# A change to a kernel

A Trainium2 kernel in raw Bass. Each change is traced through the code before it is run; then its result is given, and at the end why.

## The inputs

From the reference program:

~~~python
D_MODEL = 1024
BATCH = 1
SEQ = 512
DEPTH = 1
DEC_BATCH = 8
DEC_SEQ = 1
PAST_LEN = 4096
PAGE_SIZE = 128
D_A = D_MODEL
H_A = 8
DK_A = D_A // H_A
DV_A = D_A // H_A
D_B = D_MODEL
P_B = 64
H_B = D_B // P_B
N_STATE = 128
G_B = 2
CONV_W = 4
D_CONV_A = 2 * D_A
D_CONV_B = D_B + 2 * G_B * N_STATE
D_MIX = D_A + D_B
SPLIT_SIZES = (D_A, D_A, D_A, D_A, H_A, H_A, D_B, D_CONV_B, H_B)
D_PROJ = sum(SPLIT_SIZES)
CHUNK = 128
PEER_HEADS = 8
N_KEYS = 128
N_EXPERTS = N_KEYS * N_KEYS
D_KEY = 256
PEER_TOPK = 16
PEER_BLOCK = 256
EPS = 1e-6
kernel_name = 'hymba_mlstm_ssd_peer_step'
~~~

The reference program's inputs, by name, type and shape:

~~~text
x_prompt: float32 [1, 512, 1024]
x_sample: float32 [8, 1, 1024]
c_prompt: float32 [1, 1024]
c_sample: float32 [8, 1024]
state_mlstm_c: float32 [1, 8, 8, 128, 128]
state_mlstm_n: float32 [1, 8, 8, 128]
state_mlstm_m: float32 [1, 8, 8]
state_mlstm_conv: float32 [1, 8, 3, 2048]
state_ssm: float32 [1, 8, 16, 64, 128]
state_ssm_conv: float32 [1, 8, 3, 1536]
w_ada: float32 [1, 1024, 6144]
b_ada: float32 [1, 6144]
norm1_g: float32 [1, 1024]
norm2_g: float32 [1, 1024]
w_in: float32 [1, 1024, 6688]
mlstm_gate_b: float32 [1, 2, 8]
conv_a_w: float32 [1, 4, 2048]
conv_a_b: float32 [1, 2048]
mlstm_norm_g: float32 [1, 1024]
conv_b_w: float32 [1, 4, 1536]
conv_b_b: float32 [1, 1536]
dt_bias: float32 [1, 16]
a_log: float32 [1, 16]
d_skip: float32 [1, 16]
ssm_norm_g: float32 [1, 1024]
w_out: float32 [1, 2048, 1024]
peer_w_query: float32 [1, 1024, 2048]
peer_sub_keys: float32 [1, 2, 128, 128]
peer_u: float32 [1, 16384, 1024]
peer_v: float32 [1, 16384, 1024]
final_norm_g: float32 [1024]
~~~

## The kernel

This version passes the check below. Parts that the changes do not touch are left out, as marked.

~~~python
from contextlib import ExitStack
import concourse.bass as bass
from concourse import mybir
F32 = mybir.dt.float32
F32R = mybir.dt.float32r
BF16 = mybir.dt.bfloat16
U32 = mybir.dt.uint32
ALU = mybir.AluOpType
ACT = mybir.ActivationFunctionType
AX_X = mybir.AxisListType.X
P = 128
D = 1024
KD = D // P
T = 512
B = 8
N = T + B
HN = N // 2
# ... lines 18 to 24 left out
NQ, NK, NV, NO, NZ, NX = 0, 8, 16, 24, 32, 40
SLOTS = 52
IG0, Z0, DT0 = 4096, 4112, 6672
PH = 8
NKEY = 128
TOPK = 16
EPS = 1e-6
# ... lines 32 to 39 left out
        self.engine, self.sem, self.n = engine, sem, 0
# ... lines 41 to 44 left out
class Phase(ExitStack):
# ... lines 46 to 49 left out
    def sem(self, name):
        self.semaphores.append(self.nc.alloc_semaphore(name=name))
        return self.semaphores[-1]
# ... lines 53 to 56 left out
class Area:
    def __init__(self, nc, ctx, name, size):
        self.nc, self.name, self.views = nc, name, 0
        self.offset = -(-nc.sbuf_base // 32) * 32
        ctx.enter_context(nc.sbuf_tensor(name, [P, size], F32))
def carve(area, at, shape, dt=F32):
# ... lines 63 to 65 left out
def halves(t):
    return t.rearrange("p (a n) -> p a n", a=2)
def bcast(ap, dim, n):
    return ap.unsqueeze(dim).to_broadcast(ap.shape[:dim] + (n,) + ap.shape[dim:])
class Modulation:
    GROUPS = 4
    def __init__(self, nc, S, cols):
        self.nc, self.S, self.cols = nc, S, cols
    def multiply(self, row_bank, w):
        per = KD // self.GROUPS
# ... lines 76 to 85 left out
        at = slice(first, first + n)
        return self.nc.vector.tensor_tensor(self.S.mod[:, at, :], bank[:, 0:9 * n].rearrange("p (c s) -> p c s", s=9),
                                            bcast(self.S.vec[:, V_BADA + first:V_BADA + first + n], 2, 9), ALU.add)
class Setup:
    BLOCKS = 4
    AT_X, AT_ROWS, AT_MROWS = 16384, 20480, 21760
    def __init__(self, nc, A, S, ctx, banks, pairs, XH, XL, x_dram):
        sem = ctx.sem
        self.nc, self.A, self.S, self.XH, self.XL, self.x_dram = nc, A, S, XH, XL, x_dram
# ... lines 95 to 97 left out
        self.rows = view(self.AT_ROWS, (P, 10, P))
        self.mrows = [view(self.AT_MROWS + 512 * i, (P, 512)) for i in range(2)]
        assert self.AT_MROWS + 1024 <= (SLOTS - KD) * N
        self.hT = S.proj[:, SLOTS - KD:SLOTS, :]
        self.sums = pairs[1]
        self.ps = [banks[2], banks[3], pairs[0][:, 0, :], banks[0], banks[1], pairs[0][:, 1, :], pairs[1][:, 0, :], pairs[1][:, 1, :]]
# ... lines 104 to 137 left out
        for tile, at, src in self.loads:
# ... lines 139 to 145 left out
        A, S = self.A, self.S
# ... lines 147 to 150 left out
        for at, col, n in ((0, IG0, 8), (32, IG0 + 8, 8), (64, DT0, 16)):
# ... lines 152 to 158 left out
        nc, S = self.nc, self.S
# ... lines 160 to 168 left out
    def vector(self, dve, own):
        nc, S, ps, V = self.nc, self.S, self.ps, self.nc.vector
# ... lines 171 to 203 left out
        sample = self.hT[:, :, T:N]
        own(V.tensor_tensor(sample, sample, S.gs[:, :, 1:9], ALU.mult))
        V.tensor_tensor(sample, sample, S.mod[:, 0:KD, 1:9], ALU.add).then_inc(self.modded, 1)
        def shift(k):
            dve.wait_ge(self.x_high, 1 + min(k, 1) + k)
            h = self.hT[:, k, 0:T]
            V.tensor_scalar(h, h, S.gs[:, k, 0:1], S.mod[:, k, 0:1], ALU.mult, ALU.add).then_inc(self.shifted, 1)
# ... lines 211 to 219 left out
        nc, S, A = self.nc, self.S, self.nc.scalar.activation
# ... lines 221 to 237 left out
        S, A = self.S, self.nc.scalar.activation
# ... lines 239 to 250 left out
    def tensor(self, pe):
        nc, S, ps = self.nc, self.S, self.ps
# ... lines 253 to 290 left out
class Gates:
    def __init__(self, nc, S, R, O, ctx, spare, tail, banks):
        sem = ctx.sem
        self.nc, self.S, self.R, self.O, self.at = nc, S, R, O, 0
# ... lines 295 to 323 left out
        for at in (0, 32):
# ... lines 325 to 328 left out
        nc, S, R = self.nc, self.S, self.R
# ... lines 330 to 341 left out
        nc, S, R = self.nc, self.S, self.R
# ... lines 343 to 365 left out
        S, R, v = self.S, self.R, self.nc.vector
# ... lines 367 to 434 left out
class Ssd:
    HG = 4
    SUBS = H_B // HG
    def __init__(self, nc, S, R, O, ctx, at, banks, z_in):
        sem = ctx.sem
        self.nc, self.S, self.R, self.O, self.z_in = nc, S, R, O, z_in
# ... lines 441 to 454 left out
        self.a, self.cb, self.py, self.px = banks
        self.m = {n: sem(n + "_ssd") for n in ("bc_in", "bc_out", "x_in", "x_out", "spread", "xs", "exps", "weighed", "y_in", "y_out", "inter_in", "state", "inter_out",
                                                "t_in", "t_out", "so_in", "so_ready", "o_done")}
        self.tok = lambda slot, c: S.proj[:, slot, c * L:(c + 1) * L]
    def tensor(self, pe, s, k):
        nc, S, m, HG = self.nc, self.S, self.m, self.HG
        tok, g = self.tok, s // 2
# ... lines 462 to 534 left out
        S, m, V, HG = self.S, self.m, self.nc.vector, self.HG
# ... lines 536 to 567 left out
        S, m = self.S, self.m
# ... lines 569 to 591 left out
        S, m, V, HG = self.S, self.m, self.nc.vector, self.HG
# ... lines 593 to 609 left out
def front_phase(nc, A, S, R, O, XH, XL, x_dram):
    per = 2
# ... lines 612 to 625 left out
    before = lambda n, act: sum(1 for i in range(n) if on_act[i] == act)
# ... lines 627 to 631 left out
    with Phase(nc) as ctx:
        sb = lambda n, s, d=F32: ctx.enter_context(nc.sbuf_tensor(f"{n}_in", s, d))
        wb = [sb(f"wb{i}", [P, KD, cols]) for i in range(2)]
        wH = [sb(f"wH{i}", [P, KD, P], F32R) for i in range(2)]
        wL = [sb(f"wL{i}", [P, KD, P], F32R) for i in range(2)]
        y = sb("y", [P, 2, T])
        ps = [ctx.enter_context(nc.psum_tensor(f"ps{i}_in", [P, 2, 512], F32)) for i in range(2)]
        banks = [ctx.enter_context(nc.psum_tensor(f"bank{i}_in", [P, 512], F32)) for i in range(4)]
        w_in = [ctx.sem(f"w_in{i}_in") for i in range(2)]
        high, low, product, by_act, by_dve, own_s, convd, used = (ctx.sem(f"{n}_in") for n in ("high", "low", "product", "by_act", "by_dve", "dve_own", "convd", "used"))
# ... lines 642 to 671 left out
        def _(act):
            own = Chain(act, G.act_own)
            def move_high(n):
                if n % per == 0:
                    act.wait_ge(w_in[n // per % 2], 16 * (n // (2 * per) + 1))
                if n >= 2:
                    act.wait_ge(product, n - 1)
                nc.scalar.activation(wH[n % 2][:, :, :], wb[n // per % 2][:, :, n % per * P:(n % per + 1) * P], ACT.Identity).then_inc(high, 1)
# ... lines 680 to 740 left out
        def _(pe):
            B0.tensor(pe)
            pe.wait_ge(low, 1)
            for k in range(KD):
                pe.wait_ge(B0.x_low, k + 1)
                for h in range(2):
                    tok = slice(h * HN, (h + 1) * HN)
# ... lines 748 to 754 left out
            for n in range(1, len(chunks)):
# ... lines 756 to 758 left out
                for h in range(2):
                    tok = slice(h * HN, (h + 1) * HN)
# ... lines 761 to 816 left out
def mlstm_phase(nc, A, S, R, O):
    with Phase(nc) as ctx:
        sem = ctx.sem
        sb = lambda n, s: ctx.enter_context(nc.sbuf_tensor(n, s, F32))
# ... lines 821 to 830 left out
        bank = lambda n: ctx.enter_context(nc.psum_tensor(n, [P, 512], F32))
        qk, st = ([bank(f"{n}{i}_ml") for i in range(2)] for n in ("qk", "st"))
        trk, trv, mb, pm = (bank(n + "_ml") for n in ("trk", "trv", "mb", "pm"))
        MOD0, MODS, AHEAD = 16, 32, 4
# ... lines 835 to 938 left out
        def _(act):
# ... lines 940 to 948 left out
            def exponentials(h):
                act.wait_ge(xs, h + 1)
                nc.scalar.activation(E[h % 2][:, :, :], X[h % 2][:, :, :], ACT.Exp, scale=-1.0).then_inc(exps, 1)
            def modulation(c):
# ... lines 953 to 955 left out
                nc.scalar.activation(mrows[c % 2][:, :], row_bank, ACT.Copy).then_inc(mrows_out, 1)
            def high(h):
                act.wait_ge(hmoved, h + 1)
                nc.scalar.activation(prompt(R.aH, h), S.proj[:, NQ + h, 0:T], ACT.Copy).then_inc(a_high, 1)
# ... lines 960 to 964 left out
            def root(g):
                act.wait_ge(scored_var, g + 1)
                own(nc.scalar.activation(pair(var, g), pair(var, g), ACT.Ln))
                nc.scalar.activation(pair(var, g), pair(var, g), ACT.Exp, scale=-0.5).then_inc(rooted, 1)
            def tail_row(g):
# ... lines 970 to 972 left out
                nc.scalar.activation(tail[g], tail_bank[g % 4][0:11, :], ACT.Copy).then_inc(rowed, 1)
# ... lines 974 to 976 left out
            for h in range(H_A):
# ... lines 978 to 980 left out
                for c in range(NC):
                    n = NC * h + c
                    if c:
# ... lines 984 to 986 left out
                        nc.scalar.activation(ti[n % 2][:, :], st[n % 2][:, 130:130 + V1], ACT.Copy, scale=col(c, 1, h)).then_inc(scaled_i, 1)
# ... lines 988 to 996 left out
                if h >= 6:
                    act.wait_ge(turned, H_A)
                    for k in range(4 * (h - 6), 4 * (h - 6) + 4):
                        nc.scalar.activation(prompt(R.zH, k), S.proj[:, NZ + k, 0:T], ACT.Copy).then_inc(z_high, 1)
# ... lines 1001 to 1008 left out
            for v in range(2):
                nc.scalar.activation(R.wH[v], R.raw[0][:, :, v * P:(v + 1) * P].rearrange("p (a b) n -> p a b n", a=2), ACT.Copy).then_inc(w_high, 1)
# ... lines 1011 to 1016 left out
        def _(pool):
            own = Chain(pool, conv_own)
            v = nc.gpsimd
            def scale(f):
                pool.wait_ge(factor, f // 2 + 1)
                v.tensor_tensor(head(f), head(f), bcast(var[:, :, f], 2, P), ALU.mult).then_inc(normed, 1)
            def low(h):
                pool.wait_ge(a_high, h + 1)
                v.tensor_tensor(prompt(R.aL, h), S.proj[:, NQ + h, 0:T], prompt(R.aH, h).bitcast(F32), ALU.subtract).then_inc(a_low, 1)
# ... lines 1026 to 1038 left out
            for k in range(4):
                pool.wait_ge(z_high, k + 1)
                v.tensor_tensor(prompt(R.zL, k), S.proj[:, NZ + k, 0:T], prompt(R.zH, k).bitcast(F32), ALU.subtract).then_inc(z_low, 1)
            scale(4)
            scale(5)
            for k in range(4, KD):
                pool.wait_ge(z_high, k + 1)
                v.tensor_tensor(prompt(R.zL, k), S.proj[:, NZ + k, 0:T], prompt(R.zH, k).bitcast(F32), ALU.subtract).then_inc(z_low, 1)
# ... lines 1047 to 1058 left out
        def _(dve):
# ... lines 1060 to 1082 left out
            def centre(f):
                own(V.reduce_sum(mean[:, :, f], head(f), AX_X))
                own(V.tensor_scalar(mean[:, :, f], mean[:, :, f], 1.0 / P, None, ALU.mult))
                V.tensor_tensor(head(f), head(f), bcast(mean[:, :, f], 2, P), ALU.subtract).then_inc(centred, 1)
# ... lines 1087 to 1089 left out
            def scaled_variance(g):
# ... lines 1091 to 1093 left out
                V.tensor_scalar(pair(var, g), pair(var, g), 1.0 / P, EPS, ALU.mult, ALU.add).then_inc(scored_var, 1)
# ... lines 1095 to 1146 left out
            M.keep(pm, MOD0, MODS)
# ... lines 1148 to 1151 left out
        def _(sp):
            for key, old in (("conva", A["state_mlstm_conv"]), ("convb", A["state_ssm_conv"])):
                sp.dma_start(O["s_" + key][0, :, 0:2, :], old[0, :, 1:3, :]).then_inc(conv_out, 16)
            for c in range(MODS):
                if c >= AHEAD:
                    sp.wait_ge(m_product, c - AHEAD + 1)
                sp.dma_start(wm[c % AHEAD], wa[:, :, (MOD0 + c) * P:(MOD0 + c + 1) * P]).then_inc(wm_in[c % AHEAD], 16)
            for w, loaded in enumerate((w_first, w_second)):
                sp.wait_ge(m_product, MODS - 2 + 2 * w)
                sp.dma_start(R.raw[w], R.w_out_tile(w)).then_inc(loaded, 16)
# ... lines 1162 to 1170 left out
            sp.wait_ge(conv_out, 16 * 16)
            sp.wait_ge(o_done, 32)
            sp.wait_ge(w_first, 16)
            sp.wait_ge(w_second, 16)
def out_phase(nc, A, S, R, O, x_dram):
# ... lines 1176 to 1181 stand in the diff
    NUMERATOR = {4 + 2 * u: u for u in range(NU)}
    STORE = {5 + 2 * u: u for u in range(NU)}
    STORE.update({at_spread[B + SQ * u + SQ - 1] + 1: NU + u for u in range(NU)})
    DECAY = {max(at_spread[SQ * u] - (4 if u < NU else 2), -1 - (u == 0)): u for u in range(2 * NU)}
    LOAD_STATE = {7 + 2 * u: NU + u for u in range(NU)}
# ... lines 1187 to 1189 left out
    with Phase(nc) as ctx:
        sem = ctx.sem
        sb = lambda n, s, d=F32: ctx.enter_context(nc.sbuf_tensor(n, s, d))
        raw, wH, wL = R.raw, R.wH, R.wL
        wide = [carve(R.wstage, 2048 * i, (P, 2, D)) for i in range(2)]
        tile_of = lambda w: st[w - 10][:, :, :, :].rearrange("p b h n -> p b (h n)") if 10 <= w < 14 else wide[w % 2]
        ba, bb = sb("ba_out", [P, H_A, 28]), sb("bb_out", [P, H_B, 21])
        pick = sb("pick_out", [SPLIT, H_B], F32R)
        st = [sb(f"state{i}", [P, SQ, 8, P]) for i in range(BUFS)]
        vrow = sb("vrow", [SPLIT, D], F32R)
        brow = sb("brow", [SPLIT, 512], F32R)
        wk, qn, nd, hh, t1, t2 = (sb(f"{n}_sm", [P, B, H_A]) for n in ("wk", "qn", "nd", "hh", "t1", "t2"))
# ... lines 1202 to 1210 stand in the diff
        pr = pv[1]
        ph = ctx.enter_context(nc.psum_tensor("ph_sm", [P, 512], F32))
        pm = ctx.enter_context(nc.psum_tensor("pm_sm", [P, 512], F32))
        m = {n: sem(n + "_sm") for n in ("zeroed", "highs", "gathered", "decayed", "in0", "in1", "in2", "in3", "turned", "rows", "spread", "updated", "read", "unit", "qn_in", "den_in", "num_in",
                                         "mean_in", "meant", "sq_in", "var_in", "var_out", "rooted", "n_in", "n_out", "o_done0", "o_done1", "o_done2", "o_done3", "o_done", "dve_own", "act_own")}
        e = {n: sem(n + "_out") for n in ("high", "low", "product", "evicted", "homes", "x_in", "z_sq", "z_sum", "z_scaled", "z_rooted", "samples", "s_product", "s_rows", "s_turned",
                                          "squared", "added", "x_sum", "x_scaled")}
        w_in = [sem(f"w_in{i}_out") for i in range(2)]
        wide_in = [sem(f"wide_in{i}_out") for i in range(8)]
# ... lines 1220 to 1228 left out
        sample_of = lambda k: S.proj[:, (NQ + k if k < KD else NZ + k - KD), T:N]
        @block.sync
        def _(sp):
            def load_w(w):
                if 3 <= w < 10:
                    sp.wait_ge(e["low"], 2 * (w - 2))
# ... lines 1235 to 1238 left out
                if w < 8:
                    sp.dma_start(raw[w % 2], R.w_out_tile(w)).then_inc(w_in[w % 2], 16)
                else:
                    sp.dma_start(tile_of(w), wv[:, 2 * (w - 8):2 * (w - 7), :]).then_inc(wide_in[w - 8], 16)
# ... lines 1243 to 1253 left out
            sp.dma_start(S.xT.rearrange("p k n -> p (k n)"), x_dram).then_inc(e["x_in"], 16)
# ... lines 1255 to 1268 left out
        def _(pool):
            def move_low(v):
                pool.wait_ge(e["high"], v - 1)
                blocked = lambda t: t.rearrange("p (a b) n -> p a b n", a=2)
                nc.gpsimd.tensor_tensor(wL[v % 2], blocked(raw[v // 2 % 2][:, :, v % 2 * P:(v % 2 + 1) * P]), wH[v % 2].bitcast(F32), ALU.subtract).then_inc(e["low"], 1)
# ... lines 1274 to 1296 left out
        def _(pe):
# ... lines 1298 to 1302 left out
            def products(t):
                v = t // 2
                q, half, c = v // 4, v // 2 % 2, v % 2
                xH, xL = ((R.aH, R.aL), (R.zH, R.zL))[half]
                if t % 2 == 0:
                    if v >= 2:
                        pe.wait_ge(e["low"], v - 1)
                    if half == 0 and q:
                        pe.wait_ge(e["evicted"], 2 * (q - 1) + c + 1)
                if t in NUMERATOR:
                    pe.wait_ge(m["unit"], NUMERATOR[t] + 1)
                for k in range(4 * (t % 2), 4 * (t % 2) + 4):
                    for p, (a, b) in enumerate(((wH, xH), (wH, xL), (wL, xH))):
                        mm = nc.tensor.matmul(po[c][:, :], a[v % 2][:, k // 4, k % 4, :], b[:, k, 0:T],
                                              start=(half == 0 and k == 0 and p == 0), stop=(half == 1 and k == KD - 1 and p == 2))
                        if t in NUMERATOR and p < 2:
                            numerator(NUMERATOR[t], 4 * (k % 4) + 2 * p)
                if t % 2:
                    mm.then_inc(e["product"], 1)
            def spread(s):
                b = s % B
                if s == 0:
                    pe.wait_ge(m["rows"], 1)
# ... lines 1326 to 1328 left out
                if s < B:
                    for j in range(2):
                        mm = nc.tensor.matmul(pv[s % 2][:, j, :], pick[:, b:b + 1].to_broadcast((SPLIT, P)), vrow[:, j * 512:(j + 1) * 512], start=True, stop=True)
                else:
                    mm = nc.tensor.matmul(pv[s % 2][:, 0, :], pick[:, b:b + 1].to_broadcast((SPLIT, P)), brow[:, :], start=True, stop=True)
                mm.then_inc(m["spread"], 1)
            def numerator(u, i):
                for i in (i, i + 1):
                    b, h = SQ * u + i // H_A, i % H_A
                    mm = nc.tensor.matmul(pm[:, b * H_A + h:b * H_A + h + 1], st[u][:, b % SQ, h, :], S.proj[:, NQ + h, T + b:T + b + 1],
# ... lines 1339 to 1342 left out
            for t in range(HALVES):
                products(t)
                if t in SPREAD:
                    spread(SPREAD[t])
                if t == T_DEN:
                    pe.wait_ge(m["qn_in"], 1)
                    nc.tensor.matmul(pm[:, 64:128], S.ones[:, :], flat(qn[:, :, :]), start=True, stop=True).then_inc(m["den_in"], 1)
                    nc.tensor.transpose(ph[0:64, 0:P], S.n0[:, :], S.ident[:, :]).then_inc(m["n_in"], 1)
                if t == T_MEAN:
                    pe.wait_ge(m["mean_in"], 1)
                    nc.tensor.matmul(pm[:, 128:192], S.ones[:, :], flat(hh[:, :, :]), start=True, stop=True).then_inc(m["meant"], 1)
                if t == T_VAR:
                    pe.wait_ge(m["sq_in"], 1)
                    nc.tensor.matmul(pm[:, 192:256], S.ones[:, :], flat(t1[:, :, :]), start=True, stop=True).then_inc(m["var_in"], 1)
                if t == T_YS + 2:
                    pe.wait_ge(e["z_sq"], 1)
                    for k in range(KD):
                        mm = nc.tensor.matmul(pm[:, 256:256 + B], S.ones[:, :], xd[:, k, :], start=(k == 0), stop=(k == KD - 1))
                    mm.then_inc(e["z_sum"], 1)
            pe.wait_ge(e["samples"], 1)
            for w in range(8, 16):
# ... lines 1364 to 1378 stand in the diff
            own = Chain(act, m["act_own"])
            copy = lambda out, x: nc.scalar.activation(out, x, ACT.Copy)
            def move_high(v):
                if v >= 4:
                    act.wait_ge(w_in[v // 2 % 2], 16 * (v // 4))
                act.wait_ge(e["product"], v - 1)
                copy(wH[v % 2], raw[v // 2 % 2][:, :, v % 2 * P:(v % 2 + 1) * P].rearrange("p (a b) n -> p a b n", a=2)).then_inc(e["high"], 1)
# ... lines 1386 to 1391 left out
            copy(pick[:, :], S.pick.bitcast(F32)).then_inc(e["homes"], 1)
            act.wait_ge(m["zeroed"], 2)
            act.wait_ge(m["turned"], 1)
            copy(vrow[0:B, :].rearrange("p (a n) -> p a n", a=2), pr[0:B, :, :])
            copy(brow[0:B, :], ph[0:B, :]).then_inc(m["highs"], 1)
            for t in range(HALVES + 1):
                if t >= 2 and t % 2 == 0 and t // 2 + 1 < UNITS_OUT:
                    move_high(t // 2 + 1)
                if t in at_evict:
                    n = at_evict[t]
                    act.wait_ge(e["evicted"], n + 1)
                    if n > 2:
                        act.wait_ge(e["added"], n - 2)
                    nc.scalar.activation(x_sq[n % 2] if n else x_sum, S.xT[:, n, 0:T], ACT.Square).then_inc(e["squared"], 1)
                if t in STORE:
                    store(STORE[t])
                if t == T_VAR + 1:
                    act.wait_ge(m["var_out"], 1)
                    own(nc.scalar.activation(t2[:, :, :], t2[:, :, :], ACT.Ln))
                    nc.scalar.activation(t2[:, :, :], t2[:, :, :], ACT.Exp, scale=-0.5).then_inc(m["rooted"], 1)
                if t == T_YS + 3:
                    act.wait_ge(e["z_scaled"], 1)
                    own(nc.scalar.activation(rz[:, :], rz[:, :], ACT.Ln))
                    nc.scalar.activation(rz[:, :], rz[:, :], ACT.Exp, scale=-0.5).then_inc(e["z_rooted"], 1)
            act.wait_ge(e["x_scaled"], 1)
# ... lines 1417 to 1423 stand in the diff
            V = nc.vector
            flat = lambda t: t.rearrange("p b h -> p (b h)")
            perm = lambda t: t.rearrange("p h b -> p b h")
            V.memset(zero[:, :], 0.0).then_inc(m["zeroed"], 1)
# ... lines 1428 to 1433 stand in the diff
            dve.wait_ge(m["highs"], 1)
            V.tensor_tensor(vrow[32:32 + B, :].rearrange("p (a n) -> p a n", a=2), pr[0:B, :, :],
                            vrow[0:B, :].bitcast(F32).rearrange("p (a n) -> p a n", a=2), ALU.subtract)
            V.tensor_tensor(brow[32:32 + B, :], ph[0:B, :], brow[0:B, :].bitcast(F32), ALU.subtract).then_inc(m["rows"], 1)
# ... lines 1438 to 1441 left out
            dve.wait_ge(m["rows"], 1)
            def gather():
                for a in range(2):
                    ps = slice(64 * a, 64 * a + 64)
                    V.tensor_copy(dec[ps], bb[ps, a::2, 4:12])
                    V.tensor_copy(dt[ps], bb[ps, a::2, 12:20])
                    last = V.tensor_copy(dsk[ps], bb[ps, a::2, 20])
# ... lines 1449 to 1457 left out
            def heads(s):
# ... lines 1459 to 1461 left out
                for h in range(H_A):
                    last = V.scalar_tensor_tensor(out=st[u][:, b, h, :], in0=pv[s % 2][:, h // 4, h % 4 * P:h % 4 * P + P], scalar=wk[:, s, h:h + 1],
# ... lines 1464 to 1468 left out
            def ssd(s):
# ... lines 1470 to 1472 left out
                for c in range(KD):
                    g = c // 4
                    last = V.scalar_tensor_tensor(out=st[u][:, b, c, :], in0=pv[s % 2][:, 0, g * P:(g + 1) * P], scalar=xd[:, c, s:s + 1],
                                                  in1=st[u][:, b, c, :], op0=ALU.mult, op1=ALU.add)
                own(last)
                for c in range(KD):
                    g = c // 4
                    last = V.tensor_tensor_reduce(out=junk[:, c, :], in0=pv[s % 2][:, 0, 256 + g * P:256 + (g + 1) * P], in1=st[u][:, b, c, :],
                                                  scale=1.0, scalar=0.0, op0=ALU.mult, op1=ALU.add, accum_out=yv[:, c, s:s + 1])
# ... lines 1482 to 1485 left out
            def evict(n):
                if n == 0:
                    dve.wait_ge(e["x_in"], 16)
                dve.wait_ge(e["product"], 4 * (n // 2) + 2 + n % 2 + 1)
                V.scalar_tensor_tensor(out=S.xT[:, n, 0:T], in0=po[n % 2][:, :], scalar=S.mod[:, 16 + n, 0:1],
                                       in1=S.xT[:, n, 0:T], op0=ALU.mult, op1=ALU.add).then_inc(e["evicted"], 1)
            for t in range(HALVES + 1):
# ... lines 1493 to 1502 left out
                if t == T_DEN + 1:
                    dve.wait_ge(m["den_in"], 1)
                    dve.wait_ge(m["num_in"], NU)
                    own(V.tensor_copy(flat(nd[:, :, :]), pm[:, 64:128]))
# ... lines 1507 to 1509 left out
                    V.tensor_tensor(flat(hh[:, :, :]), pm[:, 0:64], flat(nd[:, :, :]), ALU.mult).then_inc(m["mean_in"], 1)
                    dve.wait_ge(m["n_in"], 1)
                    V.tensor_copy(nrow[:, :], ph[0:64, 0:P]).then_inc(m["n_out"], 1)
                if t == T_MEAN + 1:
                    dve.wait_ge(m["meant"], 1)
                    own(V.scalar_tensor_tensor(out=flat(hh[:, :, :]), in0=pm[:, 128:192], scalar=-1.0 / P, in1=flat(hh[:, :, :]), op0=ALU.mult, op1=ALU.add))
                    V.tensor_tensor(t1[:, :, :], hh[:, :, :], hh[:, :, :], ALU.mult).then_inc(m["sq_in"], 1)
                if t == T_VAR + 1:
                    dve.wait_ge(m["var_in"], 1)
                    V.tensor_scalar(flat(t2[:, :, :]), pm[:, 192:256], 1.0 / P, EPS, ALU.mult, ALU.add).then_inc(m["var_out"], 1)
                if t == T_HEADS + 1:
                    dve.wait_ge(m["rooted"], 1)
                    own(V.tensor_tensor(hh[:, :, :], hh[:, :, :], t2[:, :, :], ALU.mult))
# ... lines 1523 to 1528 stand in the diff
                    V.tensor_tensor(xd[:, :, :], zs, zs, ALU.mult).then_inc(e["z_sq"], 1)
                if t == T_YS + 3:
                    dve.wait_ge(e["z_sum"], 1)
                    V.tensor_scalar(rz[:, :], pm[:, 256:256 + B], 1.0 / D, EPS, ALU.mult, ALU.add).then_inc(e["z_scaled"], 1)
# ... lines 1533 to 1538 left out
            V.tensor_scalar(S.rb[:, 0:T], po[0][:, :], 1.0 / D, EPS, ALU.mult, ALU.add).then_inc(e["x_scaled"], 1)
            own(V.tensor_scalar(S.gs[:, :, :], S.mod[:, 32:32 + KD, :], 1.0, None, ALU.add))
            own(V.tensor_tensor(S.gs[:, :, :], S.gs[:, :, :], bcast(S.vec[:, V_N2:V_N2 + KD], 2, 9), ALU.mult))
            dve.wait_ge(e["s_turned"], 1)
            own(V.tensor_tensor(xd[:, :, :], ph[:, 0:KD * B].rearrange("p (k b) -> p k b", b=B), S.mod[:, 16:16 + KD, 1:9], ALU.mult))
            V.tensor_tensor(S.xT[:, :, T:N], S.xT[:, :, T:N], xd[:, :, :], ALU.add)
NB = [TOPK // (a + 1) for a in range(TOPK)]
NCAND = sum(NB)
LOW = -3.0e38
TB = 32
NTB = T // TB
JG = 4
NG = NKEY // JG
UNITS = NKEY
def query_phase(nc, A, S, XH, XL, hT, qry, PH_, PL_, buffers, sample_rows, first):
# ... lines 1554 to 1561 stand in the diff
        wb = [carve(buffers, 2048 * i, (P, KD, cols)) for i in range(2)]
        raw = lambda n: (first if n < per else wb[n // per % 2])[:, :, n % per * P:(n % per + 1) * P]
        wH = [carve(buffers, 4096 + 1024 * i, (P, KD, P), F32R) for i in range(2)]
        wL = [carve(buffers, 6144 + 1024 * i, (P, KD, P), F32R) for i in range(2)]
        rows = sb("rows", [B, D])
        rs = sb("rs", [P, B])
        sq = sb("sq", [P, KD, B])
        ps = [ctx.enter_context(nc.psum_tensor(f"ps{i}_query", [P, 2, 512], F32)) for i in range(2)]
# ... lines 1570 to 1576 stand in the diff
        x_s = S.xT[:, :, T:N]
        @block.sync
# ... lines 1579 to 1585 stand in the diff
                    sp.dma_start(sample_rows, rows[:, :]).then_inc(q["s_out"], 16)
                    sp.wait_ge(q["x_low"], KD)
                    for dst, src in ((PH_, XH), (PL_, XL)):
                        for a in range(4):
                            for g in range(4):
                                sp.dma_start(dst[32 * a:32 * a + 32, g::4, :].bitcast(F32),
                                             src[32 * g:32 * g + 32, 2 * a:2 * a + 2, 0:T].bitcast(F32)).then_inc(q["shuffled"], 16)
            sp.wait_ge(q["shuffled"], 16 * 32)
            sp.wait_ge(q["s_out"], 16)
        @block.gpsimd
        def _(pool):
# ... lines 1597 to 1607 stand in the diff
            own = Chain(act, q["act_own"])
            A_ = nc.scalar.activation
            def move_high(n):
                p = n // per
                if p and n % per == 0:
                    act.wait_ge(w_in[p % 2], 16 * ((p + 1) // 2))
                if n >= 2:
                    act.wait_ge(q["product"], n - 1)
# ... lines 1616 to 1633 stand in the diff
                    act.wait_ge(q["s_turned"], 1)
                    A_(halves(rows[:, :]), pt[0:B, :, :], ACT.Copy).then_inc(q["s_row"], 1)
        @block.tensor
        def _(pe):
            pe.wait_ge(q["s_sq"], 1)
# ... lines 1639 to 1659 stand in the diff
                        mm = nc.tensor.transpose(pt[0:B, k // 4, k % 4 * P:k % 4 * P + P], hT[:, k, T:N], S.ident[:, :])
                    mm.then_inc(q["s_turned"], 1)
        @block.vector
        def _(dve):
# ... lines 1664 to 1691 stand in the diff
WORK = 15360
class TopK:
    def __init__(self, nc, S, work, at, rows, H):
        self.nc, self.S, self.H, self.rows, self.end = nc, S, H, rows, at
        self.hit = self.part(work, H * TOPK, NCAND)
# ... lines 1697 to 1707 left out
        self.sum = self.part(work, H)
    def part(self, work, a, b=None, dt=F32):
        shape = (self.rows, a) if b is None else (self.rows, a, b)
# ... lines 1711 to 1713 left out
    def best_of(self, own, half, values, work, top, idx, lists):
        V = self.nc.vector
        at = slice(8 * half, 8 * half + 8)
# ... lines 1717 to 1728 left out
    def candidates(self, own):
        V, n, H = self.nc.vector, self.rows, self.H
# ... lines 1731 to 1735 left out
        for a in range(8):
            o = slice(off, off + NB[a])
# ... lines 1738 to 1751 left out
        at = self.half_of(part)
# ... lines 1753 to 1758 left out
    def shift(self, own):
        V = self.nc.vector
        own(V.tensor_copy(self.sum, self.best[:, :, 0]))
        return V.tensor_tensor(self.best, self.best, bcast(self.sum, 2, TOPK), ALU.subtract)
    def gates(self, own, out):
        V = self.nc.vector
# ... lines 1765 to 1768 left out
        at = self.half_of(part)
        own(self.nc.vector.reduce_sum(self.ei[:, at], self.hit[:, at, :], AX_X))
    def experts(self, own, row, column):
        V = self.nc.vector
# ... lines 1773 to 1777 left out
class Hidden:
    def __init__(self, nc, A, S, ctx, pa, hidden_dram):
        sb = lambda n, s, d=F32: ctx.enter_context(nc.sbuf_tensor(f"{n}_hid", s, d))
        self.nc, self.S, self.dram, self.pa = nc, S, hidden_dram, pa
# ... lines 1782 to 1787 left out
        self.u_in = [ctx.sem(f"u_in{i}") for i in range(2)]
        self.stored = [ctx.sem(f"ge_stored{i}") for i in range(2)]
        self.turned, self.high, self.low, self.hidden, self.gelued = (ctx.sem(f"{n}_hid") for n in ("turned", "high", "low", "hidden", "gelued"))
# ... lines 1791 to 1795 left out
    def turn(self, dve, u):
# ... lines 1797 to 1799 left out
        if u >= 2:
            dve.wait_ge(self.low, u - 1)
        self.nc.vector.transpose(self.ut[:, u % 2].rearrange("p k (b r) -> p b k r", b=4),
                                 self.u[p % 2][:, 4 * (u % 2):4 * (u % 2) + 4, :].rearrange("p b (k c) -> p b k c", k=KD)).then_inc(self.turned, 1)
    def move_high(self, act, u):
        act.wait_ge(self.turned, u + 1)
        if u >= 3:
            act.wait_ge(self.hidden, u - 2)
        self.nc.scalar.activation(self.utH[:, u % 3], self.ut[:, u % 2], ACT.Copy).then_inc(self.high, 1)
    def move_low(self, pool, u):
        pool.wait_ge(self.high, u + 1)
        if u >= 2:
            pool.wait_ge(self.hidden, u - 1)
        self.nc.gpsimd.tensor_tensor(self.utL[:, u % 2], self.ut[:, u % 2], self.utH[:, u % 3].bitcast(F32), ALU.subtract).then_inc(self.low, 1)
    def move_low_dve(self, dve, u):
        dve.wait_ge(self.high, u + 1)
        dve.wait_ge(self.low, u)
        if u >= 2:
            dve.wait_ge(self.hidden, u - 1)
        self.nc.vector.tensor_tensor(self.utL[:, u % 2], self.ut[:, u % 2], self.utH[:, u % 3].bitcast(F32), ALU.subtract).then_inc(self.low, 1)
    def hide(self, pe, u):
        pe.wait_ge(self.low, u + 1)
# ... lines 1822 to 1850 left out
def expert_phase(nc, A, S, O, qry, gates, hidden_dram, sample_rows):
# ... lines 1852 to 1859 left out
    with Phase(nc) as ctx:
        sem = ctx.sem
# ... lines 1862 to 1864 left out
        H = Hidden(nc, A, S, ctx, bank[6:8], hidden_dram)
# ... lines 1866 to 1868 left out
        at = KS.end
        res, rs, rt = carve(work, at, (P, 3, P)), carve(work, at + 384, (PH * B, 3, TOPK)), carve(work, at + 432, (B, 3, P))
# ... lines 1871 to 1875 left out
        rows = [carve(work, D * i, (P, D)) for i in range(4)]
# ... lines 1877 to 1893 left out
        wH = [carve(sc, 4096, (P, JG, T), F32R), H.utH[:, 0:2, :, :].rearrange("p a k n -> p (a k n)").rearrange("p (a b) -> p a b", b=T)]
        wL = [carve(sc, 6144, (P, JG, T), F32R), H.utL[:, :, :, :].rearrange("p a k n -> p (a k n)").rearrange("p (a b) -> p a b", b=T)]
        keys_in, keys_t, keys_s, gathered, scored, kept = (sem(n + "_sc") for n in ("keys_in", "keys_t", "keys_s", "gathered", "scored", "kept"))
        m = {n: sem(n + "_ex") for n in ("own", "shifted", "gates", "picked", "hit", "res", "res_t", "res_s", "s_shifted", "s_gates", "s_res", "s_moved",
                                         "lowered", "hot", "multiplied", "staged", "stored0", "stored1",
                                         "numbered", "us_in0", "us_in1", "xs_in0", "xs_in1", "dotted", "gelued_s", "weighed_s", "vs_in", "mixed_s", "accs")}
        v_in, a_in, g_in = ([sem(f"{n}_in{i}_v") for i in range(2)] for n in "vag")
        v_high, v_low, weighted, w_high, w_low, mixed = (sem(n + "_v") for n in ("high", "low", "weighted", "w_high", "w_low", "mixed"))
        e = {n: sem(n + "_end") for n in ("gain_in", "finished", "residual", "squared", "added", "summed", "scaled", "rooted", "turned", "ready", "y_out", "act_own",
# ... lines 1903 to 1908 left out
        def _(sp):
# ... lines 1910 to 1919 left out
            for p in range(UNITS // 2):
                H.load(sp, p)
                if p == 40:
                    sp.wait_ge(m["s_res"], 1)
                    for h in range(PH):
                        sp.dma_start(rt[:, :, h * TOPK:(h + 1) * TOPK], rs[h * B:(h + 1) * B, :, :]).then_inc(m["s_moved"], 16)
# ... lines 1926 to 2101 left out
                    V.tensor_tensor(ts[:, :, :], x_s, x_s, ALU.mult).then_inc(e["s_sq"], 1)
                if u == 109:
                    dve.wait_ge(e["s_sum"], 1)
                    V.tensor_scalar(r_s[:, :], bank[4][:, 64:64 + B], 1.0 / D, EPS, ALU.mult, ALU.add).then_inc(e["s_scaled"], 1)
# ... lines 2106 to 2162 left out
            V.tensor_scalar(r_p[:, :], bank[7][:, 0:NC], 1.0 / D, EPS, ALU.mult, ALU.add).then_inc(e["scaled"], 1)
# ... lines 2164 to 2256 left out
        def _(pe):
# ... lines 2258 to 2284 left out
            def sample(b):
# ... lines 2286 to 2325 left out
            def products(s, j, k, start=False, stop=False):
                cols = slice(k * P, (k + 1) * P)
                for x, (v, w) in enumerate(((vH, wH), (vH, wL), (vL, wH))):
                    mm = nc.tensor.matmul(bank[k], v[s][:, j, cols], w[s][:, j, :], start=(start and x == 0), stop=(stop and x == 2))
                return mm
# ... lines 2331 to 2375 left out
    S, R = Buffers(), Buffers()
    with ExitStack() as whole:
        def sb(ctx, name, shape, dt=F32):
            t = ctx.enter_context(nc.sbuf_tensor(name, shape, dt))
            return t
        S.ident = sb(whole, "ident", [P, P])
        S.ones = sb(whole, "ones", [P, P])
        S.iota = sb(whole, "iota", [P, P])
        S.vec = sb(whole, "vec", [P, NVEC])
        S.mod = sb(whole, "mod", [P, 48, 9])
        S.rb = sb(whole, "rb", [P, N])
        S.gs = sb(whole, "gs", [P, KD, 9])
        S.xarea = Area(nc, whole, "xarea", KD * N)
        S.xT = carve(S.xarea, 0, (P, KD, N))
# ... lines 2390 to 2399 left out
            S.sum9 = sb(mixers, "sum9", [P, 9])
            S.raw = sb(mixers, "raw", [P, 28, 3 + B])
# ... lines 2402 to 2432 left out
        S.accs = sb(whole, "accs", [P, KD, B])
# ... lines 2434 to 2476 left out
~~~

## The check

Each version is built for the chip and then run in the instruction-level simulator with its race detector on. The run must end, and the outputs must be finite and agree with the reference within bounds. A version can fail by a data race, a semaphore race, a deadlock, NaN or inf, wrong values, a read of memory that it has not written, or a refusal by the build. The simulator fills memory that was never written with NaN and refuses most reads of bytes that still belong to an earlier tile. The race detector takes semaphore waits and drains, with what follows from them, as order. Queue order serves between TensorE's matmuls and transposes, except in the row-tile case below; on another engine it does not order a compute instruction's write after an earlier compute instruction's read, whatever the distance. It also counts as data races, when nothing orders them, two engines on one PSUM bank and 32-partition quadrant, reads included; two matmuls from different row tiles of one tiling mode into one bank and quadrant; and two Pool instructions in which different Q7 cores both read or both write the same 16 partitions, the cores being counted from each operand's start partition. A wait on an engine's compute instruction covers its earlier compute instructions. Most reads of SBUF or PSUM bytes last written under another tensor's name are refused, padding included.

## Change 1, to the kernel above

~~~diff
--- before.py
+++ after.py
@@ -1176,6 +1176,7 @@
     SQ, BUFS = 2, 4
     NU = B // SQ
     HALVES, UNITS_OUT = 32, 16
+    GROUPS = 4
     SPREAD = {1 + s: s for s in range(B)}
     SPREAD.update({12 + 7 * j // 5: B + j for j in range(B)})
     at_spread = {s: t for t, s in SPREAD.items()}
@@ -1202,9 +1203,10 @@
         dec, dt, yv, xd = (sb(f"{n}_sm", [P, KD, B]) for n in ("dec", "dt", "yv", "xd"))
         dsk = sb("dsk_sm", [P, KD])
         rz = sb("rz_sm", [P, B])
+        sum8 = sb("sum8_sm", [P, B])
         junk = sb("junk_sm", [P, KD, P])
         zero = junk[0:SPLIT, :, :].rearrange("p a b -> p (a b)")
-        rows = junk[0:B, :, :].rearrange("p a b -> p (a b)")
+        rows = junk[:, :, :].rearrange("p a b -> p (a b)")
         nrow = sb("nrow_sm", [64, P])
         po = [ctx.enter_context(nc.psum_tensor(f"po{i}_out", [P, 512], F32)) for i in range(2)]
         pv = [ctx.enter_context(nc.psum_tensor(f"pv{i}_sm", [P, 2, 512], F32)) for i in range(2)]
@@ -1364,15 +1366,16 @@
                 pe.wait_ge(wide_in[w - 8], 16)
                 for i in range(2):
                     k = 2 * (w - 8) + i
+                    at = 32 * (k % GROUPS)
                     for c in range(2):
-                        mm = nc.tensor.matmul(pv[0][0:B, c, :], sample_of(k), tile_of(w)[:, i, c * 512:(c + 1) * 512], start=(k == 0), stop=(k == 2 * KD - 1))
+                        mm = nc.tensor.matmul(pv[0][at:at + B, c, :], sample_of(k), tile_of(w)[:, i, c * 512:(c + 1) * 512], start=(k < GROUPS), stop=(k >= 2 * KD - GROUPS))
                 mm.then_inc(e["s_product"], 1)
                 if w == 10:
                     pe.wait_ge(e["added"], KD - 1)
                     nc.tensor.matmul(po[0][:, :], S.ones[:, :], x_sum, start=True, stop=True).then_inc(e["x_sum"], 1)
             pe.wait_ge(e["s_rows"], 1)
             for k in range(KD):
-                mm = nc.tensor.transpose(ph[:, k * B:(k + 1) * B], rows[:, k * P:(k + 1) * P], S.ident[0:B, 0:B])
+                mm = nc.tensor.matmul(ph[:, k * B:(k + 1) * B], rows[:, k * P:(k + 1) * P], sum8[:, :], start=True, stop=True)
             mm.then_inc(e["s_turned"], 1)
         @block.scalar
         def _(act):
@@ -1417,7 +1420,7 @@
             own(nc.scalar.activation(S.rb[:, 0:T], S.rb[:, 0:T], ACT.Ln))
             nc.scalar.activation(S.rb[:, 0:T], S.rb[:, 0:T], ACT.Exp, scale=-0.5)
             act.wait_ge(e["s_product"], 8)
-            copy(halves(rows), pv[0][0:B, :, :]).then_inc(e["s_rows"], 1)
+            copy(halves(rows), pv[0][:, :, :]).then_inc(e["s_rows"], 1)
         @block.vector
         def _(dve):
             own = Chain(dve, m["dve_own"])
@@ -1428,6 +1431,7 @@
             dve.wait_ge(m["zeroed"], 1)
             V.tensor_copy(vrow[:, :], zero[:, :])
             V.tensor_copy(brow[:, :], zero[:, 0:512]).then_inc(m["zeroed"], 1)
+            V.tensor_copy(sum8[:, :], S.sum9[:, 0:B])
             V.tensor_copy(ba[:, :, :], S.ba)
             own(V.tensor_copy(bb[:, :, :], S.bb))
             dve.sem_inc(e["homes"], 1)
@@ -1523,6 +1527,7 @@
                     own(V.tensor_tensor(hh[:, :, :], hh[:, :, :], bcast(S.vec[:, V_GA:V_GA + 8], 1, B), ALU.mult))
                     V.tensor_tensor(qT, hh[:, :, :], perm(S.proj[:, NO:NO + 8, T:N]), ALU.mult)
                 if t == T_YS:
+                    V.memset(pv[0][:, :, :], 0.0)
                     own(V.tensor_tensor(xd[:, :, :], xs, bcast(dsk[:, :], 2, B), ALU.mult))
                     own(V.tensor_tensor(yv[:, :, :], yv[:, :, :], xd[:, :, :], ALU.add))
                     own(V.tensor_tensor(zs, yv[:, :, :], zs, ALU.mult))
@@ -1554,8 +1559,9 @@
     per = 2
     cols = per * P
     CHUNKS = 2 * PH
+    AHEAD = 5
     wv = A["peer_w_query"][0].rearrange("(k p) n -> p k n", p=P)
-    BY_POOL = (2, 4, 5, 7)
+    BY_ACT = (1, 3, 5, 7)
     with Phase(nc) as ctx:
         sb = lambda n, s: ctx.enter_context(nc.sbuf_tensor(f"{n}_query", s, F32))
         sem = ctx.sem
@@ -1570,7 +1576,7 @@
         pt = ctx.enter_context(nc.psum_tensor("pt_query", [P, 2, 512], F32))
         pm = ctx.enter_context(nc.psum_tensor("pm_query", [P, 512], F32))
         w_in = [sem(f"w_in{i}_query") for i in range(2)]
-        q = {n: sem(n + "_query") for n in ("high", "low", "product", "evicted", "shuffled", "scaled_dve", "scaled_pool", "x_high", "shifted", "x_low", "s_sq", "s_sum", "s_scaled",
+        q = {n: sem(n + "_query") for n in ("high", "low", "product", "evicted", "shuffled", "scaled", "x_high", "shifted", "shifted_act", "first_low", "x_low", "s_sq", "s_sum", "s_scaled",
                                             "s_rooted", "s_shifted", "s_high", "s_low", "s_turned", "s_row", "s_out", "dve_own", "act_own")}
         block = ctx.enter_context(nc.Block())
         sample = hT[:, :, T:N]
@@ -1579,7 +1585,7 @@
         def _(sp):
             for p in range(1, CHUNKS // per):
                 if p >= 3:
-                    sp.wait_ge(q["low"], per * (p - 1))
+                    sp.wait_ge(q["low"], per * (p - 2))
                 sp.dma_start(wb[p % 2], wv[:, :, p * cols:(p + 1) * cols]).then_inc(w_in[p % 2], 16)
                 if p == 3:
                     sp.wait_ge(q["s_row"], 1)
@@ -1597,11 +1603,7 @@
             def move_low(n):
                 pool.wait_ge(q["high"], n + 1)
                 nc.gpsimd.tensor_tensor(wL[n % 2], raw(n), wH[n % 2].bitcast(F32), ALU.subtract).then_inc(q["low"], 1)
-            for k in BY_POOL:
-                nc.gpsimd.tensor_tensor(hT[:, k, 0:T], S.xT[:, k, 0:T], S.rb[:, 0:T], ALU.mult).then_inc(q["scaled_pool"], 1)
-                if k == BY_POOL[0]:
-                    move_low(0)
-            for n in range(1, CHUNKS):
+            for n in range(2, CHUNKS):
                 move_low(n)
         @block.scalar
         def _(act):
@@ -1616,18 +1618,19 @@
                 A_(wH[n % 2], raw(n), ACT.Copy).then_inc(q["high"], 1)
             move_high(0)
             for k in range(KD):
-                if k in BY_POOL:
-                    act.wait_ge(q["scaled_pool"], BY_POOL.index(k) + 1)
-                else:
-                    act.wait_ge(q["scaled_dve"], sum(1 for i in range(k + 1) if i not in BY_POOL))
+                act.wait_ge(q["scaled"], k + 1)
                 A_(XH[:, k, 0:T], hT[:, k, 0:T], ACT.Identity, bias=S.mod[:, 24 + k, 0:1], scale=S.gs[:, k, 0:1]).then_inc(q["x_high"], 1)
-                if k == 4:
+                if k in BY_ACT:
+                    A_(hT[:, k, 0:T], hT[:, k, 0:T], ACT.Identity, bias=S.mod[:, 24 + k, 0:1], scale=S.gs[:, k, 0:1]).then_inc(q["shifted_act"], 1)
+                if k == 1:
+                    move_high(1)
+                if k == 5:
+                    act.wait_ge(q["s_shifted"], 1)
+                    A_(XH[:, :, T:N], sample, ACT.Copy).then_inc(q["s_high"], 1)
+                if k == 3:
                     act.wait_ge(q["s_scaled"], 1)
                     own(A_(rs[:, :], rs[:, :], ACT.Ln))
                     A_(rs[:, :], rs[:, :], ACT.Exp, scale=-0.5).then_inc(q["s_rooted"], 1)
-                    move_high(1)
-            act.wait_ge(q["s_shifted"], 1)
-            A_(XH[:, :, T:N], sample, ACT.Copy).then_inc(q["s_high"], 1)
             for n in range(2, CHUNKS):
                 move_high(n)
                 if n == 3:
@@ -1639,21 +1642,31 @@
             for k in range(KD):
                 mm = nc.tensor.matmul(pm[:, 0:B], S.ones[:, :], sq[:, k, :], start=(k == 0), stop=(k == KD - 1))
             mm.then_inc(q["s_sum"], 1)
-            for n, h in [(0, 0), (1, 0), (0, 1), (1, 1)] + [(n, h) for n in range(2, CHUNKS) for h in range(2)]:
-                if h == 0:
-                    pe.wait_ge(q["low"], n + 1)
-                if h == 0 and n >= 2:
+            def products(n, h, k):
+                tok = slice(h * HN, (h + 1) * HN)
+                for p, (a, b) in enumerate(((wH, XH), (wH, XL), (wL, XH))):
+                    mm = nc.tensor.matmul(ps[n % 2][:, h, 0:HN], a[n % 2][:, k, :], b[:, k, tok], start=(k == 0 and p == 0), stop=(k == KD - 1 and p == 2))
+                return mm
+            for k in range(KD):
+                pe.wait_ge(q["x_low"], k + 1)
+                for n in range(2):
+                    if k == 0:
+                        pe.wait_ge(q["first_low"], n + 1)
+                    products(n, 0, k)
+                    if k >= AHEAD:
+                        if k == AHEAD and n == 0:
+                            pe.wait_ge(q["s_low"], 1)
+                        products(n, 1, k - AHEAD)
+            for n in range(CHUNKS):
+                if n < 2:
+                    for k in range(KD - AHEAD, KD):
+                        mm = products(n, 1, k)
+                else:
+                    pe.wait_ge(q["low"], n - 1)
                     pe.wait_ge(q["evicted"], n - 1)
-                if n == 0 and h == 1:
-                    pe.wait_ge(q["s_low"], 1)
-                tok = slice(h * HN, (h + 1) * HN)
-                for k in range(KD):
-                    if n == 0 and h == 0:
-                        pe.wait_ge(q["x_low"], k + 1)
-                    for p, (a, b) in enumerate(((wH, XH), (wH, XL), (wL, XH))):
-                        mm = nc.tensor.matmul(ps[n % 2][:, h, 0:HN], a[n % 2][:, k, :], b[:, k, tok], start=(k == 0 and p == 0), stop=(k == KD - 1 and p == 2))
-                if h == 0:
-                    continue
+                    for h in range(2):
+                        for k in range(KD):
+                            mm = products(n, h, k)
                 mm.then_inc(q["product"], 1)
                 if n == 1:
                     for k in range(KD):
@@ -1664,28 +1677,40 @@
             own = Chain(dve, q["dve_own"])
             V = nc.vector
             V.tensor_tensor(sq[:, :, :], x_s, x_s, ALU.mult).then_inc(q["s_sq"], 1)
-            for k in range(KD):
-                if k not in BY_POOL:
-                    V.tensor_tensor(hT[:, k, 0:T], S.xT[:, k, 0:T], S.rb[:, 0:T], ALU.mult).then_inc(q["scaled_dve"], 1)
-            dve.wait_ge(q["s_sum"], 1)
-            V.tensor_scalar(rs[:, :], pm[:, 0:B], 1.0 / D, EPS, ALU.mult, ALU.add).then_inc(q["s_scaled"], 1)
+            def scale(k):
+                V.tensor_tensor(hT[:, k, 0:T], S.xT[:, k, 0:T], S.rb[:, 0:T], ALU.mult).then_inc(q["scaled"], 1)
             def shift(k):
                 dve.wait_ge(q["x_high"], k + 1)
                 h = hT[:, k, 0:T]
                 V.tensor_scalar(h, h, S.gs[:, k, 0:1], S.mod[:, 24 + k, 0:1], ALU.mult, ALU.add).then_inc(q["shifted"], 1)
-            shift(0)
+            def first_low(n):
+                dve.wait_ge(q["high"], n + 1)
+                V.tensor_tensor(wL[n], raw(n), wH[n].bitcast(F32), ALU.subtract).then_inc(q["first_low"], 1)
+            scale(0)
+            scale(1)
             for k in range(KD):
-                if k + 1 < KD:
-                    shift(k + 1)
-                dve.wait_ge(q["shifted"], k + 1)
+                if k not in BY_ACT:
+                    shift(k)
+                if k + 2 < KD:
+                    scale(k + 2)
+                if k in BY_ACT:
+                    dve.wait_ge(q["shifted_act"], BY_ACT.index(k) + 1)
+                else:
+                    dve.wait_ge(q["shifted"], k // 2 + 1)
                 V.tensor_tensor(XL[:, k, 0:T], hT[:, k, 0:T], XH[:, k, 0:T].bitcast(F32), ALU.subtract).then_inc(q["x_low"], 1)
-                if k == 5:
+                if k < 2:
+                    first_low(k)
+                if k == 1:
+                    dve.wait_ge(q["s_sum"], 1)
+                    V.tensor_scalar(rs[:, :], pm[:, 0:B], 1.0 / D, EPS, ALU.mult, ALU.add).then_inc(q["s_scaled"], 1)
+                if k == 4:
                     dve.wait_ge(q["s_rooted"], 1)
                     own(V.tensor_tensor(sample, x_s, bcast(rs[:, :], 1, KD), ALU.mult))
                     own(V.tensor_tensor(sample, sample, S.gs[:, :, 1:9], ALU.mult))
                     V.tensor_tensor(sample, sample, S.mod[:, 24:24 + KD, 1:9], ALU.add).then_inc(q["s_shifted"], 1)
-            dve.wait_ge(q["s_high"], 1)
-            V.tensor_tensor(XL[:, :, T:N], sample, XH[:, :, T:N].bitcast(F32), ALU.subtract).then_inc(q["s_low"], 1)
+                if k == 5:
+                    dve.wait_ge(q["s_high"], 1)
+                    V.tensor_tensor(XL[:, :, T:N], sample, XH[:, :, T:N].bitcast(F32), ALU.subtract).then_inc(q["s_low"], 1)
             for n in range(CHUNKS):
                 dve.wait_ge(q["product"], n + 1)
                 V.tensor_copy(halves(qry[:, n, :]), ps[n % 2][:, :, 0:HN]).then_inc(q["evicted"], 1)
~~~

### Trace

1. Hunks in order.
- out_phase: adds `GROUPS = 4`.
- Adds `sum8` [P, 8] (32 bytes per partition); `rows` becomes all 128 partitions of `junk`.
- PE: sample products go to `pv[0]` at partitions 32*(k%4), start for k<4, stop for k>=12; eight transposes into `ph` become matmuls against `sum8`.
- ACT: the `rows` copy covers 128 partitions.
- DVE: copies `S.sum9[:, 0:B]` to `sum8`; memsets `pv[0]` at T_YS.
- query_phase: adds `AHEAD = 5`; `BY_ACT` replaces `BY_POOL`; semaphores `scaled`, `shifted_act`, `first_low` are new.
- SP: the weight wait becomes `per * (p - 2)`.
- Pool: only `move_low(2..)` stays.
- ACT: odd k shift `hT` in place; sample steps move.
- PE: chunks 0 and 1 are interleaved over k.
- DVE: scales, shifts and low parts are interleaved, with two `first_low` calls.

2. Sample products. k=0,1,2,3 start at partitions 0,32,64,96 and clear separate quadrants of both banks; k=4 returns to partition 0 with start false and accumulates; k=12..15 stop. The Trainium skill says `has_written` is cleared per bank and quadrant, and that different column tiles may share a bank. Each group therefore keeps its own partial sum. Output starts are legal multiples of 32.

3. Does the ACT copy read unwritten or stale PSUM in partitions 8..31 of each quadrant? `V.memset(pv[0][:, :, :], 0.0)` covers both banks. It precedes `z_sq` on DVE, whose chain through `z_sum`, `z_scaled` and `z_rooted` normalises the z samples; PE waits `e["samples"]` before its first product. The producer of `samples` is left out, but it stands for those normalised samples. ACT then waits `s_product` 8. The padding holds zeros.

4. Does the memset overtake earlier reads of `pv[0]`? The last even ssd, s=14, is spread at t=20, and s=15 at t=21. `ssd(15)` contains `own(last)`, a wait on a DVE instruction later than every read by s=14. T_YS consumes the complete `yv`, so it follows. No later spread writes `pv[0]`. Ordered.

5. `rows` as [128,128] stationary and `sum8` as [128,8] moving give [128,8], the shape of the old transpose. The value is the sum over g of rows[32g+b], if sum9 has its one at p%32 == column. The lines filling sum9 are left out; its use for four-group modulation rows fits. The `sum8` copy comes before `own(V.tensor_copy(bb...))` and `sem_inc(homes)`, so reuse of homes is ordered after it. PE reads it far later, through that same chain. Every `ph` matmul is complete in itself, so bits cleared by the next start do no harm.

6. Query weights. Load p=3 overwrites `wb[1]`, last holding chunks 2 and 3. Pool now counts from n=2, so chunk 3 gives low=2, and the wait is 2*(3-2)=2. For p=7 the wait is 10, and chunk 11 gives low=10. Correct. PE waits `low >= n-1` for n>=2: n=2 needs 1, n=15 needs 14, the final total. Correct.

7. Reuse of `wH` and `wL`. `move_high(2)` waits product 1, and PE reaches that only after `first_low` 1 and the end of chunk 0. Pool's `move_low(2)` waits high 3, which follows. For n=3 product 2 serves in the same way. DVE's reads and writes in `first_low` are covered.

8. Could the new waits form a cycle? DVE: scale 0, scale 1, shift 0, scale 2, low part 0, `first_low(0)` on high 1, then scale 3, `shifted_act` 1, low part 1, `first_low(1)` on high 2. ACT: move_high(0), k=0, k=1 with its shift, move_high(1); none of these needs more than scaled 2. ACT at k=3 needs scaled 4 and `s_scaled`, both issued by DVE at k=1. DVE at k=4 needs `s_rooted`, from ACT k=3. ACT at k=5 raises `shifted_act` 3 before waiting on `s_shifted`, which DVE raised at k=4; then DVE at k=5 gets `s_high`. There is no cycle. `k // 2 + 1` gives 1,2,3,4 for k=0,2,4,6, and BY_ACT indices give 1..4.

9. PE accumulation. k=0..7 feed h=0 of both chunks; k=5,6,7 feed h=1 with 0,1,2, and the later loop supplies 3..7. Start is at 0 and stop at 7. The four groups sit in four different banks. `s_low` is awaited before the first h=1 operand. `evicted >= n-1` still protects `ps` from n=2.

10. The in-place shift on ACT, at k=1:
`A_(XH[:, k, 0:T], hT[:, k, 0:T], ACT.Identity, ...).then_inc(q["x_high"], 1)`
`A_(hT[:, k, 0:T], hT[:, k, 0:T], ACT.Identity, ...).then_inc(q["shifted_act"], 1)`
The first reads hT[:, 1, 0:512]; the second writes the same 512 columns. What orders that write after the first read? The only earlier wait is `act.wait_ge(q["scaled"], k + 1)`, which precedes both. The `x_high` increment is not waited on by ACT, and neither instruction goes through `own`. No drain stands between them.

11. Could strict FIFO on ACT close it? The skill describes the queue as FIFO, and also that back-to-back ACTIVATEs overlap by about 93 ns. The check's rule is explicit: outside TensorE, queue order does not order a write after an earlier read. The second instruction reading its own input does not help, as its write still meets the first one's read. The removed arrangement had DVE do this write after `dve.wait_ge(q["x_high"], k + 1)`, and that wait remains only for even k. The suspicion stands; the pattern recurs at k=3, 5 and 7.

12. The low part on DVE for odd k waits `shifted_act`, which covers the earlier XH write on ACT as well. Its operands are ordered. The fault lies solely between the two ACT instructions, so values would probably come out right while the detector objects.

13. Weighing: the out_phase hunks, the counts and the wait graph close on the printed lines, apart from the unseen sum9 fill. The unordered write of `hT[:, 1, 0:T]` after ACT's own read is present on every schedule. The forecast is a data race in query_phase, first at k=1.

Verdict before the run: it fails with a data race (chance of passing: 6 in 100).

### Result

The version passed the check. It also gave the right result on a Trainium2 chip.

## Why change 1 passed

A near version failed with a data race:

~~~text
RaceCondition: Single-core race (core 0)
READ(sum9) without proper synchronization with prior op WRITE(wq_first_50) that updates o_done_sm to 16, but this READ only waited on o_done_sm >= 0 since its last clear or decrement (34 increments before that are not counted). The prior op is SDMA packets on HWDGE queue of SP (qSPDynamicHW) engines 0,1,2,3,4,5,6,7,8,9,10,11,12,13,14,15 (#153 on engine 0).
[cut]
~~~

From that version to this one:

~~~diff
--- before.py
+++ after.py
@@ -1204,4 +1204,5 @@
         dsk = sb("dsk_sm", [P, KD])
         rz = sb("rz_sm", [P, B])
+        sum8 = sb("sum8_sm", [P, B])
         junk = sb("junk_sm", [P, KD, P])
         zero = junk[0:SPLIT, :, :].rearrange("p a b -> p (a b)")
@@ -1375,5 +1376,5 @@
             pe.wait_ge(e["s_rows"], 1)
             for k in range(KD):
-                mm = nc.tensor.matmul(ph[:, k * B:(k + 1) * B], rows[:, k * P:(k + 1) * P], S.sum9[:, 0:B], start=True, stop=True)
+                mm = nc.tensor.matmul(ph[:, k * B:(k + 1) * B], rows[:, k * P:(k + 1) * P], sum8[:, :], start=True, stop=True)
             mm.then_inc(e["s_turned"], 1)
         @block.scalar
@@ -1431,4 +1432,5 @@
             V.tensor_copy(vrow[:, :], zero[:, :])
             V.tensor_copy(brow[:, :], zero[:, 0:512]).then_inc(m["zeroed"], 1)
+            V.tensor_copy(sum8[:, :], S.sum9[:, 0:B])
             V.tensor_copy(ba[:, :, :], S.ba)
             own(V.tensor_copy(bb[:, :, :], S.bb))
~~~

The place most likely to break is the last PE read of out_phase. It needs a summing matrix after the weights for the next phase have begun to arrive. The near version read `S.sum9[:, 0:B]` there. The message sets that READ(sum9) against WRITE(wq_first_50), a DMA on SP's queue that raises `o_done_sm`, so sum9's bytes had been given to the query weights and nothing ordered the PE read with that write.

This version reads `sum8[:, :]`, allocated inside out_phase. `V.tensor_copy(sum8[:, :], S.sum9[:, 0:B])` stands before `own(V.tensor_copy(bb[:, :, :], S.bb))` and `dve.sem_inc(e["homes"], 1)`. By the check's rule a wait on the `bb` copy covers the earlier `sum8` copy. `homes` likely gates reuse of the area; its waiter is not printed. DVE's later `m["rows"]` increment, which PE awaits, orders PE's read of `sum8` after its writing.

The in-place ACT shift of `hT` was not reported. The second ACTIVATE reads exactly the same `hT[:, k, 0:T]` as the first before it writes. Likely the detector's record of ACT's read is then the second instruction's own; no message shows this. By the Trainium skill, ScalarE's queue is strict FIFO and takes one element per cycle per lane, so the write likely trails the first read. The chip's result was right.

The trace in hindsight. Steps 11 and 13 went wrong. Step 10 quotes `A_(XH[:, k, 0:T], hT[:, k, 0:T], ...)` followed by `A_(hT[:, k, 0:T], hT[:, k, 0:T], ...)` and rightly finds no wait or drain between them. Step 11 applied the check's sentence on queue order literally, and step 13 called the write unordered on every schedule and forecast a data race. Step 11 also asserted, without support, that the second instruction's identical read "does not help". The run contradicts that reading for this pair. The printed code showed what sets the pair apart: same engine, adjacent, same bytes and same access pattern, with the writer itself reading them. That called for lower certainty than step 13 gave.

Step 5 did reach the real risk: it placed the `sum8` copy before `homes`. It did not say which write would otherwise hit sum9. Step 12's forecast that "the detector objects" falls with step 11. The counts in steps 4, 6, 8 and 9 hold on recount.

To carry over. When a late read is added of a buffer whose area the next phase's prefetch reuses, check that the prefetch is ordered after that read, or that a private copy is taken before the semaphore that releases the area. Do not rate as certain a race between two adjacent ScalarE instructions when the later one reads and rewrites exactly the bytes that the earlier one read.
